# A change to a kernel

A Trainium2 kernel in raw Bass. Each change is traced through the code before it is run; then its result is given, and at the end why.

## The inputs

From the reference program:

~~~python
D_MODEL = 1024
BATCH = 1
SEQ = 256
DEPTH = 1
HEAD_DIM = 64
NSA_HEADS = 8
NSA_KV_HEADS = 2
NSA_GROUP = NSA_HEADS // NSA_KV_HEADS
SB_HEADS = 8
CMP_BLOCK = 32
CMP_STRIDE = 16
CMP_HIDDEN = HEAD_DIM
SEL_BLOCK = 64
SEL_TOPK = 16
WINDOW = 512
NSA_QBLOCK = 64
SB_QBLOCK = 128
N_BUCKETS = 32
MAX_DISTANCE = 128
D_FF = 4 * D_MODEL
EPS = 1e-6
FORCED_BONUS = 1e4
NEG_BLOCK = -1e9
NEG_LOGIT = -1e30
Q_A_W = NSA_HEADS * HEAD_DIM
KV_A_W = NSA_KV_HEADS * HEAD_DIM
GATE_A_W = NSA_HEADS * 3
SB_W = SB_HEADS * HEAD_DIM
IN_SPLITS = (Q_A_W, KV_A_W, KV_A_W, KV_A_W, KV_A_W, KV_A_W, KV_A_W, GATE_A_W, SB_W, SB_W, SB_W, D_MODEL, D_MODEL)
IN_WIDTH = Q_A_W + 6 * KV_A_W + GATE_A_W + 3 * SB_W + 2 * D_MODEL
MEM_LEN = 256
CHUNK = 128
SG_GROUPS = 8
SG_GROUP_DIM = 64
SG_WIDTH = SG_GROUPS * SG_GROUP_DIM
MLA_HEADS = 8
MLA_NOPE = 64
MLA_ROPE = 32
MLA_V = 64
MLA_QK = MLA_NOPE + MLA_ROPE
MLA_Q_RANK = 384
MLA_KV_RANK = 256
MLA_WIDTH = MLA_HEADS * MLA_V
MEM_HEADS = 4
COL_U = 0
def setup_inputs(seed=0):
    out = dict(first_inputs(seed))
    for name, value in second_inputs(seed + 1).items():
        if name != "x":
            out[name + "_2"] = value
    return out
def setup_inputs(seed=0):
    import zlib
    import numpy as np
    out = dict(_drawn_inputs(seed))
    spreads = {}
    factors = {'rel_bias': 3.27,
     'norm1_g': 8.0,
     'norm2_g': 5.325,
     'cmp_k_w1': 3.374,
     'cmp_k_w2': 3.211,
     'q_norm_g': 8.0,
     'k_norm_g': 8.0,
     'ffn1_norm_2': 2.901,
     'mix_norm_2': 2.846,
     'b_gate_2': 21.573,
     'sg_ln_g_2': 39.058,
     'sg_ln_b_2': 64.0,
     'mla_cq_norm_2': 8.0,
     'mla_ckv_norm_2': 8.0,
     'mla_q_norm_2': 8.0,
     'mla_k_norm_2': 8.0,
     'mem_norm_2': 8.0,
     'mem_q_norm_2': 8.0,
     'mem_k_norm_2': 8.0,
     'ffn2_norm_2': 10.623,
     'sg_b_2': 6.536}
    for name, (base, spread) in spreads.items():
        noise = np.random.default_rng([zlib.crc32(name.encode()), seed]).standard_normal(out[name].shape)
        drawn = base * np.exp(spread * noise) if base else spread * noise
        out[name] = __import__('jax').numpy.asarray(drawn.astype(out[name].dtype))
    for name, factor in factors.items():
        out[name] = (out[name] * factor).astype(out[name].dtype)
    return out
~~~

## The kernel

This version passes the check below. Parts that the changes do not touch are left out, as marked.

~~~python
from contextlib import ExitStack
import numpy as np
import concourse.bass as bass
from concourse import mybir
F32 = mybir.dt.float32
F32R = mybir.dt.float32r
I32 = mybir.dt.int32
ACT = mybir.ActivationFunctionType
ALU = mybir.AluOpType
AX = mybir.AxisListType
P = 128
T = 256
TT = T // P
D = 1024
KD = D // P
HD = 64
DFF, DFF2 = 4096, 2816
KF, KF2 = DFF // P, DFF2 // P
NEG = -1e30
EPS = 1e-6
N_CMP = 15
# ... lines 22 to 29 stand in the diff
C_BEFORE = ((0, 1, 2), (3, 4), (5, 6), (7,))
SPATIAL_AT = {2: (0,), 3: (1,), 4: (2,), 5: (3,), 6: (4,), 7: (5,), 8: (6, 7)}
SQ = 3
RING = 6
HALVES = 4
ADA_RING = 3
# ... lines 36 to 58 left out
def stream_chunks():
# ... lines 60 to 75 left out
        stationary("w_in", span(c), full)
    for b in range(4):
        stationary("w_in", span(b * HD, HD) + span((4 + b) * HD, HD), full)
# ... lines 79 to 86 stand in the diff
            stationary("w_in", span(c + b * P), full)
    for m in range(KD):
        stationary("w_up_nsa", span(m * P), [span(b * HD, HD) + span((4 + b) * HD, HD) for b in range(4)])
# ... lines 90 to 116 left out
    for b in range(RAW_GATES):
        stationary("mla_w_ukv_2", span(2 * b * P, HD) + span((2 * b + 1) * P, HD), [span(0), span(P)])
        stationary("w_in_2", span(D_GATE + b * P), full)
    for k in range(2):
        for j in range(4):
            out.append(("mla_w_ukv_2", span(k * P), span(2 * j * P + HD, HD) + span((2 * j + 1) * P + HD, HD)))
# ... lines 123 to 153 left out
def shape_constants():
# ... lines 155 to 176 left out
    buckets = np.zeros((33, 512), np.float32)
    buckets[bucket, np.arange(512)] = dist >= 0
    buckets[32] = np.where(dist >= 0, 0, NEG)
    inv = (np.float32(10000.0) ** (-np.arange(16, dtype=np.float32) / np.float32(16))).astype(np.float32)
    pair = inv[i % 16]
# ... lines 182 to 228 left out
def attn_names():
# ... lines 230 to 245 left out
    for i in range(12):
# ... lines 247 to 249 left out
        out += ["sg{}{}".format(*divmod(n, TT)) for n in SPATIAL_AT.get(i, ())]
# ... lines 251 to 256 left out
def build(nc, stream, ada, x_t, mem_t, cols_d, mats_d, buckets_d, table_d, pos_d, cmp_w2_d,
          cmp_pos_d, sg_w_d, sg_b_d, sg_ln_d, out_t):
    n_slots = stream.shape[0]
    where = plan_psum(proj_names(), attn_names(), long_names())
    with ExitStack() as ctx:
        def sb(name, shape, dt=F32):
            return ctx.enter_context(nc.sbuf_tensor(name, shape, dt))
        def sem(name):
            return ctx.enter_context(nc.semaphore(name))
        psum = [ctx.enter_context(nc.psum_tensor(f"bank{b}", [P, 512], F32)) for b in range(8)]
        rounded_view = {}
        def sb_split(name, shape):
            first = -(-nc.sbuf_base // 32) * 32
            t = sb(name, shape)
            rounded_view[t.name] = nc.alloc_sbuf_tensor_at(name + "_rounded", shape, F32R, offset=first)
            return t
        def R(ap):
            return bass.AP(rounded_view[ap.tensor.name], ap.offset, ap.ap)
# ... lines 275 to 277 left out
        def flat(t):
            return t.rearrange("p a b -> p (a b)")
        def flat4(t):
# ... lines 281 to 287 stand in the diff
        ident_rounded = sb("ident_rounded", [P, P], F32R)
        cols = sb("cols", [P, N_COLS])
        half_bias = sb("half_bias", [P, 24])
        c_act = sb("c_act", [P, 2, 8])
        half_column = sb("half_column", [P, 1])
        x = sb("x", [P, KD, T])
        u_both = sb_split("u", [P, 2 * KD, T])
        u, u_lo = u_both[:, 0::2, :], u_both[:, 1::2, :]
        body = sb_split("body", [P, 64, T])
# ... lines 297 to 308 left out
        cmp_sb = attn_a[0:CMP_ROWS, 0, :].rearrange("p (w c) -> p w c", w=2)
# ... lines 310 to 313 left out
        squares = sb("squares", [P, SQ, T])
        log_ms = sb("log_ms", [P, T])
        rinv = sb("rinv", [P, 2, T])
        row_rinv = sb("row_rinv", [P, T])
        part = sb("part", [P, 2, T])
        mem_k = sb("mem_k", [P, 4, T])
        mem_v = sb("mem_v", [P, TT, 512])
        qa = sb("qa", [P, 4, T])
        kcat = sb_split("kcat", [P, 2, 528])
        attn_b_lo2 = flat(kcat[:, :, :])[:, 0:1024].rearrange("p (b t) -> p b t", t=T)
        vcat = sb("vcat", [P, TT, 2, 2, P])
        cmp_tanh = sb("cmp_tanh", [P, 2, 16])
        cmp_turned = sb("cmp_turned", [P, 2, 16])
# ... lines 327 to 334 stand in the diff
        gate_t = sb("gate_t", [P, 8, 6])
        sbw = flat(wide[:, 16:28, :]).rearrange("p (a b c) -> p a b c", a=2, b=4)
        logit = flat(wide[:, 24:32, :]).rearrange("p (a b) -> p a b", a=2)
# ... lines 338 to 343 left out
        stats = sb("stats", [P, 2, 4, 6])
        turned = sb("turned", [P, 2, 2, 512])
        turned_c = turned[:, :, :, 384:512]
        kc_ext = turned[:, :, :, :].rearrange("p a b c -> p (a b c)")[:, 0:4 * (T + 32)].rearrange("p (w h t) -> p w h t", w=2, h=2)
        kc_windows = kc_ext.rearrange("p w h t -> p w (h t)")
        gate_raw = turned[0:24, 1, 1, 0:T]
        row_squares = turned[:, :, :, :].rearrange("p a b c -> p (a b c)").rearrange("p (k t) -> p k t", t=T)
        pos_i = sb("pos_i", [P, T], I32)
        rope_n = row_squares[:, 0:4, :]
# ... lines 353 to 358 stand in the diff
        spare += [flat(wide[:, 4 * i:4 * i + 4, :]) for i in range(6)]
        ada_early = dict(zip(ADA_BY_POOL_QUEUE + ADA_BY_SP_QUEUE + (ADA_LAST,), spare))
        c_spread = flat(mem_k[:, :, :]).rearrange("p (k c) -> p k c", c=P)
        sg_stat = sb("sg_stat", [P, TT, 12])
# ... lines 363 to 365 left out
        ada_full = [sem(f"ada_full{i}") for i in range(ADA_RING)]
# ... lines 367 to 370 left out
        loaded = {n: sem(f"loaded_{n}") for n in ("x", "x_end", "mem", "mem_end", "mem_back", "cols", "mats", "bias_in", "small", "pos", "sg", "bias")}
# ... lines 372 to 396 left out
        lines_cleared = sem("lines_cleared")
        hidden_raw, hidden_rounded, hidden_ready = sem("hidden_raw"), sem("hidden_rounded"), sem("hidden_ready")
        latent_ready, k_pe_ready = sem("latent_ready"), sem("k_pe_ready")
# ... lines 400 to 405 stand in the diff
        act_step, dve_step = sem("act_step"), sem("dve_step")
        def full(eng, name):
            b, k = where[name]
            eng.wait_ge(bank_full[b], k + 1)
        def evacuated(eng, name):
            b, k = where[name]
            eng.wait_ge(bank_free[b], k + 1)
        first_plain = [c[0] for c in stream_chunks()].index("cmp_k_w1") // SLOT
        split_slots = [n for n in range(n_slots) if not first_plain <= n < first_plain + 2 * CMP_CHUNKS // SLOT]
        nth_split = {n: q for q, n in enumerate(split_slots)}
        first_of_pool = nth_split[next(i for i, c in enumerate(stream_chunks()) if c[0] == "w_in" and c[2] == span(C_MB)) // SLOT]
# ... lines 417 to 420 left out
        def gathered_blocks(row):
            return KD - 3 if row in (ROW_1, ROW_3) else KD - 1
# ... lines 423 to 436 left out
        def bank(name):
            return psum[where[name][0]]
        def free(ins, name):
            ins.then_inc(bank_free[where[name][0]], 1)
        def mat(name):
            return mats[:, MAT[name], :]
        def col(name, i=0, rows=slice(0, P)):
# ... lines 444 to 454 left out
        LO, HI = slice(0, 64), slice(64, P)
# ... lines 456 to 459 left out
        def _(sp):
# ... lines 461 to 464 left out
            sp.dma_start(cols[:, :], cols_d).then_inc(loaded["cols"], 16)
            for half, name in ((slice(0, 4), "x"), (slice(4, 8), "x_end")):
                sp.dma_start(x[:, half, :], x_t[:, half, :]).then_inc(loaded[name], 16)
# ... lines 468 to 474 left out
            sp.dma_start(mats[:, 2:, :], mats_d[:, 2:, :]).then_inc(loaded["mats"], 16)
            for r in range(4, RING):
                load(r, r)
            sp.dma_start(buckets, buckets_d).then_inc(loaded["bias_in"], 16)
            sp.dma_start(table[:, :], table_d).then_inc(loaded["bias_in"], 16)
            sp.dma_start(cmp_w2, cmp_w2_d).then_inc(loaded["small"], 16)
            for e, rr in enumerate((LO, HI)):
                sp.dma_start(kc_ext.rearrange("p w h t -> p (w h) t")[rr, :, T - e:T - e + 32],
                             cmp_pos_d[rr, :].unsqueeze(1).to_broadcast([HD, 4, 32])).then_inc(loaded["small"], 16)
            sp.dma_start(pos_i[:, :], pos_d).then_inc(loaded["pos"], 16)
            full(sp, "ada0b")
            for half, name in ((slice(0, 4), "mem"), (slice(4, 8), "mem_end")):
                sp.dma_start(mem_n[:, half, :], mem_t[:, half, :]).then_inc(loaded[name], 16)
# ... lines 488 to 500 left out
        def _(pe):
            at = {"chunk": 0, "owed": 0, "squares": 0}
            def mm(out, lhs, rhs, start=False, stop=False):
                return nc.tensor.matmul(out, lhs, rhs, start=start, stop=stop, skip_group_check=True)
            def claim(name):
                b, k = where[name]
                if k:
                    pe.wait_ge(bank_free[b], k)
                return psum[b]
            def done(ins, name):
                ins.then_inc(bank_full[where[name][0]], 1)
                slot_at[name] = max(at["chunk"] - 1, 0) // SLOT
            def take_plain():
                c = at["chunk"]
                if c % SLOT == 0:
                    i = c // SLOT
                    pe.wait_ge(slot_full[i % RING], 16 * (i // RING + 1))
                at["chunk"] = c + 1
                c %= RING * SLOT
                return ring[:, c * P:(c + 1) * P]
# ... lines 521 to 529 left out
            def give_back(ins, chunk):
                n = chunk // SLOT - at["owed"]
                if n > 0:
                    ins.then_inc(slot_used, n)
                    at["owed"] += n
            def project(name, k, rhs, ready=None):
                ps = claim(name)
                hi, lo = rhs
                for i in range(k):
                    chunk = at["chunk"]
# ... lines 540 to 546 left out
            def project_wide(name, k, rhs, ready=None):
                ps = claim(name)
                hi, lo = rhs
                for i in range(k):
                    chunk = at["chunk"]
# ... lines 552 to 557 left out
            def project_first(name, rhs, rounded, ready, before, halfway=None):
                ps = claim(name)
                hi, lo = rhs
                chunk = at["chunk"]
# ... lines 562 to 575 left out
            def project_tokens(names, k, lhs, width, halfway=None, ready=None):
                ps = [claim(n) for n in names]
                hi, lo = lhs
                for i in range(k):
                    if halfway and i == k // 2:
                        halfway()
                    chunk = at["chunk"]
# ... lines 583 to 602 left out
            def sum_gathered(name, row):
                ps = claim(name)
                pe.wait_ge(row_gathered, row - ROW_1 + 1)
                n = gathered_blocks(row)
                mm(ps[:, 0:T], mat("ones"), row_squares[:, n - 1, :], True)
                for i in range(n, KD):
                    pe.wait_ge(row_squares_ready, row * KD + i + 1)
                    ins = mm(ps[:, 0:T], mat("ones"), row_squares[:, i, :], stop=i == KD - 1)
                done(ins, name)
            def sum_row(name, row, src):
                ps = claim(name)
                for i in range(KD):
                    pe.wait_ge(row_squares_ready, row * KD + i + 1)
                    ins = mm(ps[:, 0:T], mat("ones"), src[:, i, :], i == 0, i == KD - 1)
                done(ins, name)
# ... lines 618 to 621 left out
            def ada_part(j):
                pe.wait_ge(ada_used, ada_steps_through(j))
                name = f"ada{j}"
                done(ada_columns(claim(name), j, 0), name)
            u_parts, hidden_parts, mem_parts = (u, u_lo), (hidden, hidden_lo), (mem_hi, mem_lo)
            def shift_chunk(c):
# ... lines 628 to 630 left out
                ps = bank(name) if two else claim(name)
# ... lines 632 to 634 left out
                if two == 3:
                    done(ins, name)
            def scale_columns(half):
                pe.wait_ge(scale_summed, 8 * half + 8)
                name = f"ada1{'ab'[half]}"
                ps = claim(name)
                for i in range(4 * half, 4 * half + 4):
                    ins = mm(ps[:, i:i + 1], ada_acc[:, 1, i * P:(i + 1) * P], half_column[:, :], True, True)
                done(ins, name)
# ... lines 644 to 655 left out
            ps = claim("mem_ss")
            pe.wait_ge(mem_summed, 3)
            done(mm(ps[:, 0:T], mat("ones"), mem_squares[:, 0, :], True, True), "mem_ss")
            project("ga", KD, u_parts)
            pe.wait_ge(loaded["bias_in"], 32)
            done(mm(claim("bias")[0:8, 0:512], table[:, :], buckets[:, :], True, True), "bias")
            pe.wait_ge(loaded["small"], 48)
            for n in ("kc", "vc", "ks", "kw"):
                project(n, KD, u_parts)
            pe.wait_ge(loaded["mats"], 16)
# ... lines 666 to 670 left out
                project(f"kb{b}", KD, u_parts)
                if b == 0:
                    sum_squares("qa3", "halves")
# ... lines 674 to 692 stand in the diff
                    ps = claim(f"cmp_turn_{n}")
                    done(mm(ps[:, 0:2 * N_CMP], cmp_sb[:, w, :], mats[0:CMP_ROWS, MAT["spread"], 0:2 * N_CMP],
                            True, True), f"cmp_turn_{n}")
                evacuated(pe, "ga")
                ps = claim("ga_turn")
                for t in range(TT):
                    ins = mm(ps[:, t * 24:(t + 1) * 24], gate_raw[:, t * P:(t + 1) * P], mats[0:24, MAT["ident"], 0:24], t == 0, t == TT - 1)
                done(ins, "ga_turn")
            def cmp_out():
                evacuated(pe, "cmp_turn_k")
                ps = claim("cmp_out_k")
                done(mm(ps[:, 0:N_CMP], cmp_w2[:, 0, :], cmp_turned[:, 0, 0:N_CMP], True, True), "cmp_out_k")
                evacuated(pe, "cmp_turn_v")
                ps = claim("cmp_out_v")
                done(mm(ps[0:N_CMP, 0:P], cmp_turned[:, 1, 0:N_CMP], cmp_w2[:, 1, :], True, True), "cmp_out_v")
            def cmp_sum():
                evacuated(pe, "cmp_out_k")
                done(mm(claim("ss_cmp")[:, 0:N_CMP], mat("halves"), cmp_k[:, 1, 0:N_CMP], True, True), "ss_cmp")
            def sb_scores(h):
                evacuated(pe, f"kb{h // 2}")
                evacuated(pe, f"qb{h // 2}")
                ps = claim(f"sbz{h}")
                mm(ps[:, 0:T], pair_k[:, h, 0:P], pair_q[:, h // 2, :], True)
                done(mm(ps[:, T:T + P], pair_k[:, h, P:T], pair_q[:, h // 2, P:T], stop=True), f"sbz{h}")
            def sb_logits(h):
# ... lines 718 to 720 left out
                mm(ps[:, 0:T], mat("neg_suffix"), soft[:, 0:T])
                mm(ps[:, P:T], mat("neg_ones"), soft[:, T:T + P])
                mm(ps[:, T:T + P], mat("neg_suffix"), soft[:, T:T + P])
# ... lines 724 to 726 left out
                masks = R(mat("not_before")).unsqueeze(1).to_broadcast([P, 2, P])
                mm(diagonal, ident_rounded[:, :], masks, stop=True).then_inc(sb_logits_ready, 1)
            def pair_values(b, name, weights):
                ps = claim(name)
                for s, own in enumerate((LO, HI)):
                    mm(ps[own, 0:T], pair_v[:, 0, 2 * b + s, own], weights(s)[:, 0:T], True)
                for s, own in enumerate((LO, HI)):
                    ins = mm(ps[own, P:T], pair_v[:, 1, 2 * b + s, own], weights(s)[:, T:T + P], stop=True)
                done(ins, name)
            def sb_values(b):
                for s in range(2):
                    evacuated(pe, f"sbz{2 * b + s}")
                pair_values(b, f"sbo{b}", lambda s: sbw[:, s, 3, :])
            def nsa_scores(i):
                q0, q1, k = qa[:, i // 2, 0:P], qa[:, i // 2, P:T], kcat[:, i % 2, :]
                ps = claim(f"nsa{i}a")
                mm(ps[:, 0:T], q0, k[:, 0:T], True)
                done(mm(ps[:, T:2 * T], q1, k[:, 272:528], stop=True), f"nsa{i}a")
                ps = claim(f"nsa{i}b")
                mm(ps[:, 0:272], q1, k[:, 0:272], True)
                done(mm(ps[:, 272:288], q0, k[:, T:272], stop=True), f"nsa{i}b")
            def turn_block(ps, at_col, src):
                return nc.tensor.transpose(ps[:, at_col:at_col + P], src, mat("ident"))
# ... lines 750 to 808 left out
            for m in range(KD):
# ... lines 810 to 813 left out
                if m == 0:
                    pe.wait_ge(loaded["mem_back"], 32)
# ... lines 816 to 860 left out
            def sum_k_squares(b):
                for h in (2 * b, 2 * b + 1):
                    pe.wait_ge(k_squares_ready, h + 1)
                    done(mm(claim(f"ss_uk{h}")[:, 0:T], mat("ones"), k_squares[:, 2 * (h % 2) + b % 2, :], True, True),
# ... lines 865 to 875 left out
            def scores(i):
                if i < 8:
                    ps = claim(f"mla{i}")
                    mm(ps[:, 0:P], pair_q[:, i, 0:P], pair_k[:, i, 0:P], True)
                    done(mm(ps[:, P:384], pair_q[:, i, P:T], pair_k[:, i, :], stop=True), f"mla{i}")
                else:
                    h = i - 8
                    evacuated(pe, f"qm{h}")
                    evacuated(pe, f"mem_k{h}")
                    ps = claim(f"mem{h}")
                    mm(ps[:, 0:T], qa[:, h, 0:P], mem_k[:, h, :], True)
                    done(mm(ps[:, T:2 * T], qa[:, h, P:T], mem_k[:, h, :], stop=True), f"mem{h}")
            def turn(i):
                pe.wait_ge(weights_ready, 8 + i + 1)
                w = logit[:, 1 - i % 2, :]
                if i < 8:
                    ps = claim(f"mlat{i}")
                    for j in range(3):
                        ins = turn_block(ps, j * P, w[:, j * P:(j + 1) * P])
                    done(ins, f"mlat{i}")
                else:
                    ps = claim(f"memt{i - 8}")
# ... lines 898 to 901 left out
                    done(ins, f"memt{i - 8}")
            def latent_values(b):
                for s in range(2):
                    evacuated(pe, f"mlat{2 * b + s}")
                pair_values(b, f"mlao{b}", lambda s: turned[:, s, 0, :])
            def memory_values(h):
                w = turned[:, h % 2, 0, :]
                evacuated(pe, f"memt{h}")
                ps = claim(f"memo{h}")
                mm(ps[:, 0:T], mem_v[:, 0, h * P:(h + 1) * P], w[:, 0:T], True)
                done(mm(ps[:, 0:T], mem_v[:, 1, h * P:(h + 1) * P], w[:, T:2 * T], stop=True), f"memo{h}")
            for n in ("uv0", "uv1", "mem_v0", "mem_v1"):
                evacuated(pe, n)
            pe.wait_ge(normed, 16)
            scores(0)
            for b in range(2, 4):
                project(f"su{b}", KD, u_parts)
            def spatial(b, c):
# ... lines 920 to 926 stand in the diff
                    project(f"gate{2 * i + RAW_GATES + 1}", KD, u_parts)
                elif i == 10:
                    pe.wait_ge(sg_ready, 4)
                    for m in range(KD):
                        project(f"br_a{m}", 4, (attn_a, attn_a_lo2))
                else:
                    for m in range(KD):
# ... lines 934 to 939 left out
                        project(f"br_b{m}", 4, (attn_b, attn_b_lo2), (lambda i: evacuated(pe, f"mlao{i}")) if m == 0 else None)
# ... lines 941 to 945 left out
                        memory_values(i - 9)
                    turn(i)
# ... lines 948 to 953 stand in the diff
                first = T if m in (1, 3) else 0
                return bank(f"mix2_{m}")[:, first:first + T]
            def mix_step(m, k):
                chunk = at["chunk"]
                w_hi, w_lo = take()
                give_back(mm(mix_out(m), w_hi, R(merged[:, k, :]), k == 0 and m not in (1, 3)), chunk)
                mm(mix_out(m), w_hi, R(merged_lo2[:, k, :]))
                return mm(mix_out(m), w_lo, R(merged[:, k, :]), stop=k == KD - 1)
            for m in (0, 2, 4, 5):
                claim(f"mix2_{m}")
            for k in range(KD // 2):
                for m in C_BEFORE[k]:
                    project(f"br_c{m}", 4, (attn_c, attn_c_lo2), (lambda i: evacuated(pe, f"memo{i}")) if m == 0 else None)
# ... lines 967 to 969 left out
            for m in range(MIX_EARLY):
# ... lines 971 to 974 left out
                slot_at[f"mix2_{m}"] = (at["chunk"] - 1) // SLOT
# ... lines 976 to 981 left out
        def _(pool):
            def load_ada(n):
                if n < ADA_EARLY + ADA_RING:
                    full(pool, "ada0b")
                else:
                    pool.wait_ge(ada_used, n - ADA_EARLY - ADA_RING + 1)
                pool.dma_start(ada_ring[:, (n - ADA_EARLY) % ADA_RING, :], ada[n]).then_inc(ada_full[(n - ADA_EARLY) % ADA_RING], 16)
# ... lines 989 to 993 left out
            def split_slot(q):
                pool.wait_ge(slot_rounded, q + 1)
                w = slot_weights(split_slots[q])
                pool.tensor_tensor(R(w), w, R(slot_round(q)), ALU.subtract).then_inc(slot_split_by_pool, 1)
            for n in range(ADA_EARLY, ADA_EARLY + ADA_RING):
                load_ada(n)
            evacuated(pool, "bias")
            pool.memset(vcmp, 0.0).then_inc(zeros_ready, 1)
            pool.dma_start(bias_rows, bias_line).then_inc(bias_stored, 16)
# ... lines 1003 to 1007 left out
            pool.dma_start(bias, bass.AP(bias_rows.tensor, bias_rows.offset, [[1, P], [512, 8], [1, T]])
                           ).then_inc(loaded["bias"], 16)
            pool.memset(bias_cmp[:, :, 0, :], NEG).then_inc(bias_cmp_filled, 1)
            pool.wait_ge(bias_cmp_filled, 1)
            pool.wait_ge(loaded["bias"], 16)
            for t, seen in enumerate((P // CMP_STRIDE - 1, N_CMP)):
                pool.tensor_copy(bias_cmp[:, :, t, 0:seen], backwards(bias, (seen - 1) * CMP_STRIDE, seen, CMP_STRIDE)).then_inc(lines_ready, 1)
            for n in range(ADA_EARLY + ADA_RING, ADA_LATE + ADA_RING):
# ... lines 1016 to 1022 left out
            def gather_squares(row, last):
                for i in range(1, gathered_blocks(row)):
                    split_slots_until(f"{last}{i}")
                    pool.wait_ge(row_squares_ready, row * KD + i + 1)
                    ins = pool.tensor_tensor(row_squares[:, i, :], row_squares[:, i - 1, :], row_squares[:, i, :], ALU.add)
                    if i < gathered_blocks(row) - 1:
# ... lines 1029 to 1033 left out
            evacuated(pool, "sbz7")
            pool.wait_ge(mem_stored, 32)
            pool.dma_start(R(mem_hi), mem_parts_kept[0]).then_inc(loaded["mem_back"], 16)
            split_slots_until("mb5")
            pool.wait_ge(logits_ready, 8)
            pool.dma_start(R(mem_lo), mem_parts_kept[1]).then_inc(loaded["mem_back"], 16)
            gather_squares(ROW_1, "mix")
            split_slots_until("mem_v1")
            for n in range(ADA_LATE + ADA_RING, 48):
                load_ada(n)
            pool.wait_ge(ada_used, ada_steps_through(5))
            pool.dma_start(sg_w[:, :, :], sg_w_d).then_inc(loaded["sg"], 16)
# ... lines 1046 to 1053 stand in the diff
                gather_squares(row, last)
            split_slots_until("f2d7")
        @block.scalar
        def _(act):
# ... lines 1058 to 1060 left out
            def round_slot(q, n):
# ... lines 1062 to 1064 left out
                a(R(slot_round(q)), slot_weights(n), ACT.Copy).then_inc(slot_rounded, 1)
# ... lines 1066 to 1069 left out
            def taken(name):
                ahead(name)
                evacuated(act, name)
# ... lines 1073 to 1092 left out
            def row_inv(name, reach=HALVES):
                n_row[0] += 1
                output(name, reach)
                free(a(log_ms[:, :], bank(name)[:, 0:T], ACT.Ln, scale=1.0 / D, bias=col("eps")), name)
                evacuated(act, name)
                a(row_rinv[:, :], log_ms[:, :], ACT.Exp, scale=-0.5).then_inc(row_rinv_ready, 1)
                act.wait_ge(row_rinv_ready, n_row[0])
            def round_row(row, hi, lo):
                for i in range(KD):
                    act.wait_ge(u_normed, (row - (row > ROW_2)) * KD + i + 1)
                    a(R(hi[:, i, :]), lo[:, i, :], ACT.Copy).then_inc(u_rounded, 1)
            def shift_row(row, shift, meanwhile=None):
                for i in range(KD):
                    if meanwhile and i in (2, 6):
                        ahead(meanwhile, i // 6)
                    act.wait_ge(u_normed, (row - (row > ROW_2)) * KD + i + 1)
                    a(R(u[:, i, :]), u_lo[:, i, :], ACT.Identity,
                      bias=mod[:, shift * 8 + i:shift * 8 + i + 1]).then_inc(u_rounded, 1)
            def copy(dst, name, src=None, **kw):
                output(name)
                free(a(dst, bank(name)[:, 0:T] if src is None else src, ACT.Copy, **kw), name)
            def spread_heads(dst, name):
                output(name)
                src = bank(name)[:, :].rearrange("p (b s d) -> p b s d", s=2, d=HD)
                dst = dst.rearrange("p (b s) c -> p b s c", s=2)
                a(dst[:, :, 0, 0:HD], src[:, :, 0, :], ACT.Copy)
                free(a(dst[:, :, 1, HD:P], src[:, :, 1, :], ACT.Copy), name)
            nc.scalar.preload_act_table_set("exp_and_others")
            act.wait_ge(loaded["cols"], 16)
            a(c_act[:, 0, :], cols[:, AT["c"]:AT["c"] + 8], ACT.Tanh, scale=0.5).then_inc(c_tanh_ready, 1)
            nc.scalar.preload_act_table_set("natural_log_exp_and_others")
            act.wait_ge(loaded["x"], 16)
            row_square(merged, x, lambda i: act.wait_ge(loaded["x_end"], 16) if i == KD // 2 else None)
# ... lines 1126 to 1134 left out
            for t in range(TT):
                output(f"vsw{t}")
                src = bank(f"vsw{t}")[:, 0:256].rearrange("p (r s d) -> p r s d", r=2, d=HD)
                a(vcat[:, t, :, 0, 0:HD], src[:, :, 0, :], ACT.Copy)
                free(a(vcat[:, t, :, 1, HD:P], src[:, :, 1, :], ACT.Copy), f"vsw{t}")
            act.wait_ge(loaded["mem"], 16)
            row_square(mem_squares, mem_n, lambda i: act.wait_ge(loaded["mem_end"], 16) if i == KD // 2 else None)
# ... lines 1142 to 1146 left out
            for w, n in enumerate(("kc", "vc")):
                output(n)
                for h, own in enumerate((LO, HI)):
                    for e, rr in enumerate((LO, HI)):
                        ins = a(kc_ext[rr, w, h, 0:T - e], bank(n)[own, e:T], ACT.Copy)
# ... lines 1152 to 1154 left out
            inv_rms("ks", HD, None)
            for b in range(4):
                square(f"qa{b}")
                inv_rms(f"qa{b - 1}" if b else "kw", HD, (lambda: taken((None, "ks", "kw", "qa0")[b])) if b else None)
            inv_rms("qa3", HD, lambda: taken("qa1"))
            act.wait_ge(loaded["mats"], 16)
            a(ident_rounded[:, :], mat("ident"), ACT.Copy).then_inc(mask_rounded, 1)
            a(R(mat("not_before")), mat("not_before"), ACT.Copy).then_inc(mask_rounded, 1)
            for b in range(4):
                output(f"kb{b}")
                ps = bank(f"kb{b}")
                a(pair_k[LO, 2 * b, :], ps[LO, 0:T], ACT.Copy)
                free(a(pair_k[HI, 2 * b + 1, :], ps[HI, 0:T], ACT.Copy), f"kb{b}")
            for b in range(4):
# ... lines 1169 to 1175 stand in the diff
                step(a(w[:, 0, :], bank(f"sbz{h}")[:, 0:384], ACT.Abs))
                step(a(w[:, 0, :], w[:, 0, :], ACT.Exp, scale=-1.0))
                a(w[:, 1, :], w[:, 0, :], ACT.Ln, bias=1.0).then_inc(sb_log_ready, 1)
# ... lines 1179 to 1183 left out
            for h in range(8):
                copy(gates[:, h, :], f"ma{h}")
                if h == 0:
                    nc.scalar.preload_act_table_set("exp_and_others")
                    for w, n in enumerate("kv"):
                        output(f"cmp_turn_{n}")
                        for s, rr in enumerate((LO, HI)):
# ... lines 1191 to 1195 left out
                if h == 1:
                    output("cmp_out_k")
                    a(cmp_k[:, 0, 0:N_CMP], bank("cmp_out_k")[:, 0:N_CMP], ACT.Copy)
# ... lines 1199 to 1202 left out
                    a(vcmp[0:N_CMP, 0, 0:HD], ps[0:N_CMP, 0:HD], ACT.Copy)
                    free(a(vcmp[0:N_CMP, 1, HD:P], ps[0:N_CMP, HD:P], ACT.Copy), "cmp_out_v")
                if h == 2:
                    output("ss_cmp")
                    free(a(cmp_k[:, 2, 0:N_CMP], bank("ss_cmp")[:, 0:N_CMP], ACT.Ln, scale=1.0 / HD, bias=col("eps")), "ss_cmp")
# ... lines 1208 to 1218 left out
            def nsa_exp(i):
                w = logit[:, 1 - i % 2, :]
                at = [w[:, 0:128], w[:, 128:256], w[:, 256:512], w[:, 512:768], w[:, 768:768 + N_CMP], w[:, 784:784 + N_CMP]]
                exps(i, {k: (s, s) for k, s in enumerate(at)})
            nsa_exp(0)
            nc.scalar.preload_act_table_set("exp_and_others")
            for i in range(8):
# ... lines 1226 to 1229 left out
                for br, c in enumerate("sw"):
                    output(f"nsat{i}{c}")
                    ps = bank(f"nsat{i}{c}")
                    a(turned[:, i % 2, br, 0:384], ps[:, 0:384], ACT.Copy)
                    free(a(turned_c[0:N_CMP, i % 2, br, :], ps[0:N_CMP, 384:512], ACT.Copy), f"nsat{i}{c}")
# ... lines 1235 to 1237 left out
            def round_merged(before, lo, first=None, then=None):
                for m in range(KD):
# ... lines 1240 to 1244 left out
                    a(R(merged[:, m, :]), lo[:, m, :], ACT.Copy).then_inc(merged_rounded, 1)
# ... lines 1246 to 1249 left out
            def round_hidden(i):
                a(R(hidden[:, i, :]), hidden_lo[:, i, :], ACT.Copy).then_inc(hidden_rounded, 1)
# ... lines 1252 to 1266 left out
            def copy_half(dst, name):
                output(name)
                a(dst, bank(name)[:, T:2 * T], ACT.Copy).then_inc(half_copied, 1)
            for m in range(KF):
# ... lines 1271 to 1275 left out
                else:
                    copy_half(part[:, m % 2, :], f"w1_{m}")
# ... lines 1278 to 1283 stand in the diff
                if after is None:
                    ahead(f"{last}{i}")
                evacuated(act, f"{last}{i}")
                a(R(u[:, i, :]), x[:, i, :], ACT.Copy, scale=col(gain, i)).then_inc(u_rounded, 1)
# ... lines 1288 to 1314 left out
            def round_raw(i):
                taken(f"f1d{i}")
                a(R(raw[:, i, :]), x[:, i, :], ACT.Copy, scale=col("mix_norm_2", i)).then_inc(raw_rounded, 1)
# ... lines 1318 to 1326 left out
            def latent_block(i, name, gain, k):
                square(name)
                free(a(latent[:, i, :], bank(name)[:, 0:T], ACT.Copy, scale=col(gain, k)), name)
# ... lines 1330 to 1426 left out
        def _(dve):
# ... lines 1428 to 1430 left out
            def split_slot(q, n):
# ... lines 1432 to 1435 left out
                v.tensor_tensor(R(w), w, R(slot_round(q)), ALU.subtract).then_inc(slot_split, 1)
# ... lines 1437 to 1459 left out
            def norm_row(hi, lo, src, gain, row, shift=None, meanwhile=None):
                dve.wait_ge(row_rinv_ready, row + 1)
# ... lines 1462 to 1466 left out
                for i in range(KD):
                    dve.wait_ge(u_rounded, row * KD + i + 1)
# ... lines 1469 to 1476 left out
            def ada_step():
# ... lines 1478 to 1482 left out
                dve.wait_ge(ada_full[r], 16 * (n // ADA_RING + 1))
# ... lines 1484 to 1510 left out
            v.memset(mat("ones"), 1.0).then_inc(ones_ready, 1)
# ... lines 1512 to 1515 left out
            v.tensor_scalar(c_spread, c_act[:, 1, :].unsqueeze(2).to_broadcast([P, KD, P]), 0.5, None, ALU.mult).then_inc(c_spread_ready, 1)
            v.tensor_scalar(half_bias[:, :], cols[:, AT["b_gate_2"]:AT["b_gate_2"] + 24], 0.5, None, ALU.mult).then_inc(half_bias_ready, 1)
            def scale_chunk(chunk):
                half, two = divmod(chunk, 4)
                acc = ada_acc[:, 1, half * 512:(half + 1) * 512]
                dve.wait_ge(ada_early_full[1, chunk], 16)
                for e in range(2):
# ... lines 1523 to 1525 left out
                    else:
                        dve.wait_ge(scale_summed, 2 * chunk + e)
# ... lines 1528 to 1548 left out
            def low_part_of_u(i):
                dve.wait_ge(u_rounded, ROW_X * KD + i + 1)
                v.scalar_tensor_tensor(out=R(u_lo[:, i, :]), in0=u_lo[:, i, :], scalar=mod[:, i:i + 1], in1=R(u[:, i, :]),
                                       op0=ALU.add, op1=ALU.subtract).then_inc(u_ready, 1)
# ... lines 1553 to 1690 left out
            dve.wait_ge(loaded["bias"], 16)
# ... lines 1692 to 1708 left out
            def rest_of_merged(n, m, lo):
                dve.wait_ge(merged_rounded, n + 1)
                v.tensor_tensor(R(lo[:, m, :]), lo[:, m, :], R(merged[:, m, :]), ALU.subtract).then_inc(merged_ready, 1)
            def rest_of_hidden(n, i):
                dve.wait_ge(hidden_rounded, n + 1)
                v.tensor_tensor(R(hidden_lo[:, i, :]), hidden_lo[:, i, :], R(hidden[:, i, :]), ALU.subtract).then_inc(hidden_ready, 1)
# ... lines 1715 to 1743 left out
            def rope_steps():
                dve.wait_ge(loaded["pos"], 16)
# ... lines 1746 to 1766 left out
            def add_half(dst, name, copies):
                dve.wait_ge(half_copied, copies)
                free(v.tensor_tensor(dst, bank(name)[:, 0:T], dst, ALU.add), name)
                evacuated(dve, name)
            steps = rope_steps()
            for m in range(KF):
# ... lines 1773 to 1779 left out
                else:
                    output(f"w1_{m}")
                    add_half(part[:, m % 2, :], f"w1_{m}", m - W1_WIDE + 1)
                    v.scalar_tensor_tensor(out=hidden_lo[:, m, :], in0=part[:, m % 2, :], scalar=0.0, in1=part[:, m % 2, :],
# ... lines 1784 to 1789 stand in the diff
                full(dve, name)
                halves = bank(name)[:, :].rearrange("p (h t) -> p h t", h=2)
# ... lines 1792 to 1794 left out
            def add_and_split(last, gate, gain, row, reach_later=False):
                def low_part(i):
                    dve.wait_ge(u_rounded, row * KD + i + 1)
                    v.scalar_tensor_tensor(out=R(u_lo[:, i, :]), in0=x[:, i, :], scalar=gain[:, i:i + 1], in1=R(u[:, i, :]),
                                           op0=ALU.mult, op1=ALU.subtract).then_inc(u_ready, 1)
# ... lines 1800 to 1810 left out
                evacuated(dve, f"{last}{KD - 1}")
                low_part(KD - 1)
            add_and_split("w2_", lambda m: mod[:, 40 + m:41 + m], gains("ffn1_norm_2"), ROW_2)
            def raw_low_part(i):
                dve.wait_ge(raw_rounded, i + 1)
                v.scalar_tensor_tensor(out=R(raw_lo[:, i, :]), in0=x[:, i, :], scalar=gains("mix_norm_2")[:, i:i + 1],
                                       in1=R(raw[:, i, :]), op0=ALU.mult, op1=ALU.subtract).then_inc(raw_ready, 1)
# ... lines 1818 to 1823 left out
            def swiglu(p, row, before):
                dve.wait_ge(row_rinv_ready, row + 1)
# ... lines 1826 to 1839 left out
                for m in range(KD):
# ... lines 1841 to 1844 left out
                    if row == ROW_2 and m:
                        raw_low_part(m - 1)
                if row == ROW_2:
# ... lines 1848 to 1852 left out
            for first, n, last, sums, meanwhile in ((0, 3, "cq2", "ss_cq", "ckv1"), (3, 2, "ckv1", "ss_ckv", "qm0")):
# ... lines 1854 to 1856 left out
                for i in range(first, first + n):
# ... lines 1858 to 1866 left out
                    v.tensor_tensor(R(lo), lo, R(z), ALU.subtract).then_inc(latent_ready, 1)
# ... lines 1868 to 1906 left out
                step(v.bn_stats(sg_stat[:, t, 0:6], sg_v[:, t, :]))
                ins = v.bn_aggr(sg_stat[:, t, 6:8], sg_stat[:, t, 0:6])
            ins.then_inc(sg_var_ready, 1)
# ... lines 1910 to 1916 stand in the diff
                    step(v.tensor_tensor(s, s, sg_ln[:, 0, :], ALU.mult))
                    v.tensor_tensor(s, s, sg_ln[:, 1, :], ALU.add).then_inc(sg_ln_ready, 1)
            def logits(i):
# ... lines 1920 to 1922 left out
                if i < 8:
# ... lines 1924 to 1927 left out
                    v.scalar_tensor_tensor(out=w[:, 0:P], in0=ps[:, 0:P], scalar=scale, in1=mat("not_after"), op0=ALU.mult, op1=ALU.add)
                    v.tensor_scalar(w[:, P:T], ps[:, P:T], scale, None, ALU.mult)
                    free(v.scalar_tensor_tensor(out=w[:, T:384], in0=ps[:, T:384], scalar=scale, in1=mat("not_after"),
# ... lines 1931 to 1959 left out
            def spatial_output(b, c):
                if c == 0:
                    taken(f"su{b}")
                name = f"sg{b}{c}"
                output(name)
                for s, rr in enumerate((LO, HI)):
# ... lines 1966 to 1968 left out
                if c == TT - 1:
                    taken(name)
                    step(v.tensor_copy(R(attn_a[:, b, :]), attn_a_lo2[:, b, :]))
                    v.tensor_tensor(R(attn_a_lo2[:, b, :]), attn_a_lo2[:, b, :], R(attn_a[:, b, :]), ALU.subtract).then_inc(sg_ready, 1)
# ... lines 1973 to 2014 left out
def lay_out(a):
# ... lines 2016 to 2023 left out
    for n in ("cmp_k_w1", "cmp_v_w1"):
        pairs = sq[n].reshape(2 * CMP_CHUNKS, P, HD)
# ... lines 2026 to 2035 left out
    mats, buckets, consts = shape_constants()
# ... lines 2037 to 2076 left out
~~~

## The check

Each version is built for the chip and then run in the instruction-level simulator with its race detector on. The run must end, and the outputs must be finite and agree with the reference within bounds. A version can fail by a data race, a semaphore race, a deadlock, NaN or inf, wrong values, a read of memory that it has not written, or a refusal by the build. The simulator fills memory that was never written with NaN and refuses most reads of bytes that still belong to an earlier tile. The race detector takes semaphore waits and drains, with what follows from them, as order. Queue order serves between TensorE's matmuls and transposes, except in the row-tile case below; on another engine it does not order a compute instruction's write after an earlier compute instruction's read, whatever the distance. It also counts as data races, when nothing orders them, two engines on one PSUM bank and 32-partition quadrant, reads included; two matmuls from different row tiles of one tiling mode into one bank and quadrant; and two Pool instructions in which different Q7 cores both read or both write the same 16 partitions, the cores being counted from each operand's start partition. A wait on an engine's compute instruction covers its earlier compute instructions. Most reads of SBUF or PSUM bytes last written under another tensor's name are refused, padding included.

## Change 1, to the kernel above

~~~diff
--- before.py
+++ after.py
@@ -22,8 +22,11 @@
 CMP_CHUNKS = 8
 CMP_ROWS = 35
 CMP_STRIDE = 16
+CMP_OWN = (slice(0, CMP_ROWS), slice(64, 64 + CMP_ROWS))
 SLOT = 8
 RAW_GATES = 4
+SG_B_ROWS = (0, 32)
+SG_B_AT = 14
 MIX_BANKS = (3, 3, 4, 4, 5, 6)
 W1_WIDE = 9
 MIX_EARLY = len(MIX_BANKS)
@@ -79,8 +82,8 @@
     for c in (C_KB, C_QB):
         for b in range(4):
             stationary("w_in", span(c + b * P), full)
-    for name in ("cmp_k_w1", "cmp_v_w1"):
-        for j in range(CMP_CHUNKS):
+    for j in range(CMP_CHUNKS):
+        for name in ("cmp_k_w1", "cmp_v_w1"):
             out.append((name, j, None))
     for c in (C_MA, C_MB):
         for b in range(KD):
@@ -281,7 +284,7 @@
             return t.rearrange("p a b c d -> p (a b c d)")
         ring = sb_split("ring", [P, RING * SLOT * P])
         rounded = sb_split("rounded", [P, HALVES * SLOT * P])
-        ada_ring = sb("ada_ring", [P, ADA_RING, D])
+        ada_ring = sb_split("ada_ring", [P, ADA_RING, D])
         ada_acc = sb_split("ada_acc", [P, 2, D])
         mod = sb("mod", [P, 48])
         mats = sb_split("mats", [P, len(MATRICES), P])
@@ -327,8 +330,8 @@
         cmp_k = sb("cmp_k", [P, 4, 16])
         pair_v = sb("pair_v", [P, TT, 8, P])
         bias_cmp = sb("bias_cmp", [P, 8, TT, N_CMP])
-        lines = sb("lines", [P, 1024])
-        buckets, bias_line, sg_b = lines[0:33, 0:512], lines[0:8, 512:1024], lines[0:1, :]
+        lines = sb_split("lines", [P, 1024])
+        buckets, bias_line = lines[0:33, 0:512], lines[0:8, 512:1024]
         vcmp = lines[:, 0:256].rearrange("p (s c) -> p s c", s=2)
         table = sb("table", [33, 8])
         gate_tanh = sb("gate_tanh", [P, TT, 24])
@@ -353,6 +356,7 @@
         rope = ada_ring[:, 0, :].rearrange("p (b t) -> p b t", t=T)
         sg_w = ada_ring[:, 1, :].rearrange("p (g t) -> p g t", t=P)
         sg_ln = ada_ring[:, 2, :].rearrange("p (w f) -> p w f", w=2)
+        sg_b_rounded = ada_ring[0:64, 0, :]
         spare = [ada_ring[:, i, :] for i in range(ADA_RING)]
         spare += [flat(bias[:, 0:4, :]), flat(bias[:, 4:8, :]), flat(attn_b), flat(qa[:, :, :]), flat(mem_v[:, :, :])]
         spare += [flat(pair_q[:, 4 * i:4 * i + 4, :]) for i in range(2)]
@@ -400,6 +404,7 @@
         rope_angle_ready, rope_ready = sem("rope_angle_ready"), sem("rope_ready")
         sg_var_ready, sg_dev_ready, sg_ln_ready = sem("sg_var_ready"), sem("sg_dev_ready"), sem("sg_ln_ready")
         sg_ready = sem("sg_ready")
+        sg_b_hi_ready, sg_b_ready = sem("sg_b_hi_ready"), sem("sg_b_ready")
         branches_added = sem("branches_added")
         gelu_ready, raw_gate_ready = sem("gelu_ready"), sem("raw_gate_ready")
         ones_ready = sem("ones_ready")
@@ -674,19 +679,20 @@
             for b in range(4):
                 project(f"qb{b}", KD, u_parts)
             ada_part(2)
-            for w, n in enumerate("kv"):
-                evacuated(pe, n + "c" if n == "v" else "kc")
-                name = f"cmp_hid_{n}"
-                ps = claim(name)
-                for i in range(CMP_CHUNKS):
-                    chunk = at["chunk"]
-                    pair = take_plain()
-                    for j in (2 * i, 2 * i + 1):
-                        ins = mm(ps[0:CMP_ROWS, 0:HD], kc_windows[:, w, 2 * j:2 * j + 545:CMP_STRIDE],
-                                 pair[:, j % 2 * HD:(j % 2 + 1) * HD], j == 0, j == 2 * CMP_CHUNKS - 1)
-                    if i < CMP_CHUNKS - 1:
-                        give_back(ins, chunk)
-                done(ins, name)
+            evacuated(pe, "kc")
+            evacuated(pe, "vc")
+            hid = [claim(f"cmp_hid_{n}")[CMP_OWN[w], 0:HD] for w, n in enumerate("kv")]
+            for i in range(CMP_CHUNKS):
+                chunk = at["chunk"]
+                pairs = [take_plain(), take_plain()]
+                for j in (2 * i, 2 * i + 1):
+                    for w, n in enumerate("kv"):
+                        ins = mm(hid[w], kc_windows[:, w, 2 * j:2 * j + 545:CMP_STRIDE],
+                                 pairs[w][:, j % 2 * HD:(j % 2 + 1) * HD], j == 0, j == 2 * CMP_CHUNKS - 1)
+                        if j == 2 * CMP_CHUNKS - 1:
+                            done(ins, f"cmp_hid_{n}")
+                if i < CMP_CHUNKS - 1:
+                    give_back(ins, chunk)
             def cmp_turn():
                 for w, n in enumerate("kv"):
                     evacuated(pe, f"cmp_hid_{n}")
@@ -920,7 +926,7 @@
                 name = f"sg{b}{c}"
                 ps = claim(name)
                 mm(ps[:, 0:T], sg_v[:, c, b * P:(b + 1) * P], sg_w[:, 2 * b:2 * b + 2, :], True)
-                done(mm(ps[:, 0:T], mat("ones"), lines[:, b * T:(b + 1) * T], stop=True), name)
+                done(mm(ps[:, 0:T], R(mat("ones")[0:64, :]), R(lines[0:64, b * T:(b + 1) * T]), stop=True), name)
             for i in range(12):
                 if i < 10:
                     project(f"gate{2 * i + RAW_GATES}", KD, u_parts)
@@ -948,6 +954,7 @@
                 if i == 2:
                     pe.wait_ge(sg_ln_ready, TT)
                     pe.wait_ge(sg_w_ready, 1)
+                    pe.wait_ge(sg_b_ready, 1)
                 for n in SPATIAL_AT.get(i, ()):
                     spatial(*divmod(n, TT))
             def mix_out(m):
@@ -1046,8 +1053,9 @@
             pool.dma_start(sg_ln[:, :, :], sg_ln_d).then_inc(loaded["sg"], 16)
             pool.memset(lines[:, :], 0.0).then_inc(lines_cleared, 1)
             pool.wait_ge(lines_cleared, 1)
-            pool.dma_start(sg_b, sg_b_d).then_inc(loaded["sg"], 16)
-            pool.wait_ge(loaded["sg"], 48)
+            for row in SG_B_ROWS:
+                pool.dma_start(lines[row:row + 1, :], sg_b_d).then_inc(loaded["sg"], 16)
+            pool.wait_ge(loaded["sg"], 64)
             pool.affine_select(out=sg_w[:, :, :], in_=sg_w[:, :, :], compare_op=ALU.is_ge, fill=0.0, base=0,
                                pattern=[[0, 8], [1, P]], channel_multiplier=-1).then_inc(sg_w_ready, 1)
             for row, last in ((ROW_2, "w2_"), (ROW_3, "f1d"), (ROW_4, "mix2_")):
@@ -1169,7 +1177,7 @@
                 copy(pair_q[:, b, :], f"qb{b}", scale=HD ** -0.5)
             for w, n in enumerate("kv"):
                 copy(cmp_sb[:, w, :].rearrange("p (r c) -> p r c", r=2), f"cmp_hid_{n}",
-                     bank(f"cmp_hid_{n}")[0:CMP_ROWS, 0:HD].unsqueeze(1).to_broadcast([CMP_ROWS, 2, HD]))
+                     bank(f"cmp_hid_{n}")[CMP_OWN[w], 0:HD].unsqueeze(1).to_broadcast([CMP_ROWS, 2, HD]))
             def sb_log(h):
                 output(f"sbz{h}")
                 w = sbw[:, h % 2, :, :]
@@ -1278,6 +1286,9 @@
                 if m:
                     act.wait_ge(hidden_raw, m)
                     round_hidden(m - 1)
+                if m == SG_B_AT:
+                    act.wait_ge(loaded["sg"], 64)
+                    a(R(sg_b_rounded), lines[0:64, :], ACT.Copy).then_inc(sg_b_hi_ready, 1)
             act.wait_ge(hidden_raw, KF)
             round_hidden(KF - 1)
             def round_and_square(row, last, i, gain, after):
@@ -1784,6 +1795,10 @@
                                            op0=ALU.max, op1=ALU.mult).then_inc(hidden_raw, 1)
                 if m:
                     rest_of_hidden(m - 1, m - 1)
+                if m == SG_B_AT + 1:
+                    dve.wait_ge(sg_b_hi_ready, 1)
+                    v.tensor_copy(R(lines[0:32, :]), R(sg_b_rounded[0:32, :]))
+                    v.tensor_tensor(R(lines[32:64, :]), lines[32:64, :], R(sg_b_rounded[32:64, :]), ALU.subtract).then_inc(sg_b_ready, 1)
             rest_of_hidden(KF - 1, KF - 1)
             dve.wait_ge(mod_ready, 4)
             def add_both(name, m, gate):
@@ -1910,7 +1925,7 @@
             def sg_norm():
                 ahead("su3")
                 dve.wait_ge(sg_dev_ready, 1)
-                dve.wait_ge(loaded["sg"], 48)
+                dve.wait_ge(loaded["sg"], 64)
                 for t in range(TT):
                     s = sg_v[:, t, :]
                     step(v.tensor_scalar(s, s, sg_stat[:, t, 6:7], sg_stat[:, t, 9:10], ALU.subtract, ALU.mult))
~~~

### Trace

**Step 1. The hunks.**
1. Constants: `CMP_OWN` (partitions 0..34 and 64..98), `SG_B_ROWS = (0, 32)`, `SG_B_AT = 14`.
2. The stream interleaves `cmp_k_w1` and `cmp_v_w1` chunks.
3. `ada_ring` becomes `sb_split`.
4. `lines` becomes `sb_split`; `sg_b` goes.
5. `sg_b_rounded = ada_ring[0:64, 0, :]`, the bytes of `rope`.
6. Semaphores `sg_b_hi_ready`, `sg_b_ready`.
7. PE claims `cmp_hid_k` and `cmp_hid_v` together and interleaves their matmuls.
8. The bias matmul of `spatial` becomes float32r over 64 rows.
9. PE waits `sg_b_ready` at `i == 2`.
10. Pool loads `sg_b_d` twice; `loaded["sg"]` reaches 64.
11. ACT reads `cmp_hid_*` at `CMP_OWN[w]`.
12. ACT writes `R(sg_b_rounded)` at `m == 14` of its w1 loop.
13. DVE writes `R(lines[0:64])` at `m == 15`.
14. `sg_norm` waits 64.

**Step 2. Stream order and slots (hunks 2, 7).** The 16 plain chunks are k0, v0, k1, v1, ..., and `pairs = [take_plain(), take_plain()]` takes k then v. `first_plain` still finds k0 first. Call its chunk c0, a multiple of 8. Trip i starts at c0+2i. `give_back` at i=0 returns earlier slots; i=1..3 give 0; i=4 has chunk c0+8 and returns the first plain slot, whose readers i=0..3 come earlier on PE. At i=7 `ins` already carries `done`, and `give_back` is skipped. `lay_out` past `pairs = ...` is left out. The indices agree.

**Step 3. Two claims at once (hunk 7).** Can the second claim wait on the first bank's release? If both names sat in one bank with k and k+1, `claim` for v would wait for `bank_free` to count the free of `cmp_hid_k`, which follows a `done` issued after that claim: a deadlock. `plan_psum` and `proj_names` are left out. With two banks, each group has `start` at j=0 in its own zero region, and no bits are cleared across groups. The v output covers 64..98, quadrants 2 and 3, starting at a legal column position. Both matmuls use all 128 rows, so no row tiles differ.

**Step 4. ACT copy (hunk 11).** It reads PSUM 64..98 and writes `cmp_sb` at 0..34. The existing `kc_ext[rr, ...]` copy from `bank(n)[own, ...]` moves between 0 and 64 already; the count here is 35 partitions, all written by the matmuls, behind `output(name)`. Nothing unwritten is read.

**Step 5. `loaded["sg"]` (hunks 10, 14).** Four DMAs (`sg_w`, `sg_ln`, two rows) give 4×16 = 64. Pool, ACT and DVE all wait for 64, the total, which only all four completions meet. Rows 0 and 32 are disjoint, and both follow `pool.wait_ge(lines_cleared, 1)`. ACT's read of `lines[0:64, :]` therefore sees the memset and both rows, under the plain name.

**Step 6. Deadlock from the earlier wait?** ACT now stops at m=14 until Pool issues the DMAs. Pool first runs `split_slots_until("mem_v1")`, `load_ada` and `wait_ge(ada_used, ada_steps_through(5))`. The later `mod_ready >= 4` suggests the ada steps run inside the w1 loop, but the trips on which they run (lines 1773 to 1779) are left out. A cycle cannot be shown.

**Step 7. The write to `ada_ring[0:64, 0, :]` (hunks 5, 12).** Who else uses these 4096 bytes per partition?
- The ada loads into ring slot 0 and their readers: Pool waits `ada_used >= ada_steps_through(5)` before the `sg` DMAs, and ACT waits for those DMAs. That chain orders ACT's write after them.
- `rope = ada_ring[:, 0, :]`, viewed as [P, 4, T]. `steps = rope_steps()` is created just before DVE's w1 loop, so it is a generator advanced somewhere from there on; its body is left out. `sg_w` and `sg_ln` take slots 1 and 2, and slot 0 is left to `rope`.

If DVE writes `rope` before m=15, then ACT's write at m=14 waits only on `hidden_raw >= 14` and `loaded["sg"]`, and a rope write in DVE's trip 13 after that increment, or trip 14, would be unordered. An earlier one would be overwritten and later refused under the other name. If DVE writes `rope` after m=15, it follows two DVE reads of `R(sg_b_rounded)`. DVE's later `dve.wait_ge(hidden_rounded, ...)` at m=17 and on follows ACT's `hidden_raw` waits on DVE instructions issued after those reads, which orders it. `rope` can also not be written before the last ada use of slot 0. The printed scratch `rope_n = row_squares[:, 0:4, :]` holds part of the intermediate work. The trip of the first write to `rope` is not printed, so this stays open as the main risk.

**Step 8. DVE's two instructions (hunk 13).** `dve.wait_ge(sg_b_hi_ready, 1)` orders both after ACT's copy, including their overwrite of `lines`, which ACT read. The copy writes partitions 0..31; the subtract reads and writes 32..63. They are disjoint, so no wait between them is needed. The subtract's two SBUF inputs both start at partition 32, the same quadrant, which keeps it out of the hang rule in the Trainium skill's "VectorE: DVE Perf Modes". It reads `lines[32:64]` plain, last written plain by Pool, and `R(sg_b_rounded[32:64])`, written by ACT under the rounded name. `sg_b_ready` on the second covers the first, by the check's own rule.

**Step 9. The bias matmul (hunk 8).** Row 0 holds hi, row 32 holds bias − hi, the other 62 rows hold 0; a sum with ones gives the bias. `R(lines[0:64, b*T:(b+1)*T])` for b=0..3 spans columns 0..1023, all written under the rounded name, and PE waits `sg_b_ready` at i=2 before `SPATIAL_AT[2]`.

The other operand is `R(mat("ones")[0:64, :])`. Who writes those bytes under `mats_rounded`? The printed writer is `v.memset(mat("ones"), 1.0).then_inc(ones_ready, 1)`, under the name `mats`. The SP DMA fills `mats[:, 2:, :]`, also plain. The one printed rewrite of a matrix under the rounded name is `a(R(mat("not_before")), mat("not_before"), ACT.Copy)`, made so that `R(mat("not_before"))` may be read. The diff adds none for `ones`. An existing one is also excluded by plain reads: `sum_k_squares` reads `mat("ones")` plain after the mask rounding, the old `spatial` read it plain, and `sum_gathered` for `ROW_4` reads it plain afterwards. So the bytes belong to `mats` when PE reads them as `mats_rounded`, and the check refuses a matmul's read of bytes last written under another tensor's name. This occurs at `spatial(0, 0)` on every schedule.

**Step 10. Tiling and space.** The 64-row matmul writes `ps[:, 0:T]` after a 128-row one; they are different tiling modes, and the check counts only row tiles of one mode, so PE queue order serves. Whether the build refuses a float32r operand produced by a plain memset, the Trainium skill does not say. `sb_split` aliases the same offset and adds no SBUF.

**Step 11. Weighing.** A shared bank (step 3), a cycle (step 6) or a `rope` clash (step 7) would be met earlier, but each rests on lines left out and is only possible. The read of `ones` under the rounded name is shown by printed lines and is certain once the run reaches i=2. The forecast is a refused read of bytes held under another name, with a build refusal of that operand as the next most likely result.

Verdict before the run: it reads memory that it has not written, or goes out of bounds (chance of passing: 22 in 100).

### Result

The version read memory that it had not written, or went out of bounds.

~~~text
RuntimeError: Attempt to read data for sbuf tensor mats_rounded_53 (id: 16) accessed memory that's potentially conflicting with
  - mats (line 266, 
~~~

## Trying a fix

Step 9 found this fault. The message's `mats_rounded_53` is the bias matmul's operand `R(mat("ones")[0:64, :])`; its holder `mats` is the name under which `v.memset(mat("ones"), 1.0)` wrote. The message is cut after `line 266,`. A separately written rounded copy is one cure; `sum_gathered` still reads the plain ones.

~~~diff
--- before.py
+++ after.py
@@ -927,5 +927,5 @@
                 ps = claim(name)
                 mm(ps[:, 0:T], sg_v[:, c, b * P:(b + 1) * P], sg_w[:, 2 * b:2 * b + 2, :], True)
-                done(mm(ps[:, 0:T], R(mat("ones")[0:64, :]), R(lines[0:64, b * T:(b + 1) * T]), stop=True), name)
+                done(mm(ps[:, 0:T], ident_rounded[0:64, :], R(lines[0:64, b * T:(b + 1) * T]), stop=True), name)
             for i in range(12):
                 if i < 10:
@@ -1289,4 +1289,5 @@
                 if m == SG_B_AT:
                     act.wait_ge(loaded["sg"], 64)
+                    a(ident_rounded[0:64, :], mat("ones")[0:64, :], ACT.Copy)
                     a(R(sg_b_rounded), lines[0:64, :], ACT.Copy).then_inc(sg_b_hi_ready, 1)
             act.wait_ge(hidden_raw, KF)
~~~

ACT writes the ones as float32r into `ident_rounded`, whose printed reader, `sb_logits`, is past by the w1 loop; `hidden_raw` orders the write after it. `sg_b_hi_ready` and `sg_b_ready` carry the write to PE. No space is added. The main risks are a later use of the identity in left-out lines and the open `rope` ordering of step 7, which a race report could still show. Both seem less likely than a pass. Chance of passing: 77 in 100.

The patched version passed the check.

The run confirms that a copy written under the name `ident_rounded` ends the refusal; the patched version was not run on a chip. The patch cures the fault and keeps the 64-row float32r matmul. The operand is meant to hold 1.0 in either tensor, so what the patch mends is the name under which the bytes were written; no run shows that a chip would have computed anything else without it. It gives up the identity in rows 0 to 63 of `ident_rounded`. That no left-out line needs it later was a guess, which the simulator run bears out. The new ACT copy could also stand on DVE before the instruction that increments `sg_b_ready`.

## Why change 1 failed

The check's own rule decides the case: most reads of bytes last written under another tensor's name are refused, and this matmul's is one of them. Before the change, `spatial` read its constant operand under the plain name, the name of its writer. The read of `R(mat("not_before"))` was protected by `a(R(mat("not_before")), mat("not_before"), ACT.Copy)`.

The refusal concerns names: the bytes were written long before, in order. What TensorE on a chip does with plainly written fp32 read as float32r was not run.

The trace in hindsight. Step 9 decided it, by the right cause, and it holds.

Steps 2, 3, 6 and 7 rested on left-out lines: `lay_out`, `plan_psum`, the trips of the ada steps, and `rope_steps`. Step 7 guessed that `rope_steps` is a generator. The patched version differs only in the ones operand and the ACT copy that fills it, so for the simulator these doubts close: the two claims do not deadlock, ACT's wait for `loaded["sg"]` at 64 forms no cycle, and the write to `sg_b_rounded` does not clash with `rope`. Step 10's doubt closes as well, since the build accepted the operand and the failure came in the run.

To carry over. When a change moves an operand to an aliased view such as `R(...)`, find for each operand of that instruction, constants like `ones` included, the last writer of its bytes and check that it wrote under the aliased name. If other readers still use the plain name afterwards, the same bytes can, for most reads, serve both only when they are written again under the reader's name in between; otherwise a second copy serves.
